# A change to a kernel

A Trainium2 kernel in Tile. Each change is traced through the code before it is run; then its result is given, and at the end why.

## The inputs

From the reference program:

~~~python
D_MODEL = 1024
BATCH = 1
SEQ = 1024
DEPTH = 1
DEC_BATCH = 8
DEC_SEQ = 4
PAST_LEN = 4096
PAGE_SIZE = 128
N_HEADS_A = 8
N_KV_A = 2
HD_A = 64
GROUP_A = N_HEADS_A // N_KV_A
WINDOW = 128
BLOCK = WINDOW
ROPE_THETA = 500000.0
ROPE_DIM = HD_A // 4
N_HEADS_R = 4
DK_R = 128
DV_R = 256
RET_CHUNK = 128
RET_THETA = 10000.0
D_FF = 3 * D_MODEL
CONV_W = 3
EPS = 1e-6
NEG_INF = -1e30
Q_A = N_HEADS_A * HD_A
KV_A = N_KV_A * HD_A
QK_R = N_HEADS_R * DK_R
V_R = N_HEADS_R * DV_R
D_IN = Q_A + 2 * KV_A + 2 * QK_R + 2 * V_R + 2 * D_MODEL
kernel_name = 'hybrid_swa_sink_retention_convffn_step'
_drawn_inputs = setup_inputs
def setup_inputs(seed: int = 0) -> dict:
    key = jax.random.key(seed)
    ks = jax.random.split(key, 20)
    F2 = 2 * D_FF
    def nrm(k, shape, scale):
        return jax.random.normal(k, shape, jnp.float32) * scale
    return {
        'x_prompt': nrm(ks[0], (BATCH, SEQ, D_MODEL), 1.0),
        'x_sample': nrm(ks[1], (DEC_BATCH, DEC_SEQ, D_MODEL), 1.0),
        'cache_k': nrm(ks[2], (DEPTH, DEC_BATCH, WINDOW, N_KV_A, HD_A), 1.0),
        'cache_v': nrm(ks[3], (DEPTH, DEC_BATCH, WINDOW, N_KV_A, HD_A), 1.0),
        'state_ret': nrm(ks[4], (DEPTH, DEC_BATCH, N_HEADS_R, DK_R, DV_R), 0.3),
        'state_conv': nrm(ks[5], (DEPTH, DEC_BATCH, CONV_W - 1, F2), 1.0),
        'w_in': nrm(ks[6], (DEPTH, D_MODEL, D_IN), D_MODEL ** -0.5),
        'attn_sinks': nrm(ks[7], (DEPTH, N_HEADS_A), 0.5),
        'w_a_proj': nrm(ks[8], (DEPTH, Q_A, D_MODEL), Q_A ** -0.5),
        'w_r_proj': nrm(ks[9], (DEPTH, V_R, D_MODEL), V_R ** -0.5),
        'w_o': nrm(ks[10], (DEPTH, D_MODEL, D_MODEL), D_MODEL ** -0.5),
        'g_pre_mix': 1.0 + nrm(ks[11], (DEPTH, D_MODEL), 0.05),
        'g_post_mix': 1.0 + nrm(ks[12], (DEPTH, D_MODEL), 0.05),
        'g_pre_ffn': 1.0 + nrm(ks[13], (DEPTH, D_MODEL), 0.05),
        'g_post_ffn': 1.0 + nrm(ks[14], (DEPTH, D_MODEL), 0.05),
        'w_up': nrm(ks[15], (DEPTH, D_MODEL, F2), D_MODEL ** -0.5),
        'conv_w': nrm(ks[16], (DEPTH, CONV_W, F2), CONV_W ** -0.5),
        'conv_b': nrm(ks[17], (DEPTH, F2), 0.01),
        'w_down': nrm(ks[18], (DEPTH, D_FF, D_MODEL), D_FF ** -0.5),
    }
def setup_inputs(seed=0):
    import zlib
    import numpy as np
    out = dict(_drawn_inputs(seed))
    spreads = {}
    factors = {'attn_sinks': 22.64, 'conv_b': 6.899}
    for name, (base, spread) in spreads.items():
        noise = np.random.default_rng([zlib.crc32(name.encode()), seed]).standard_normal(out[name].shape)
        drawn = base * np.exp(spread * noise) if base else spread * noise
        out[name] = __import__('jax').numpy.asarray(drawn.astype(out[name].dtype))
    for name, factor in factors.items():
        out[name] = (out[name] * factor).astype(out[name].dtype)
    return out
~~~

## The kernel

This version passes the check below. Parts that the changes do not touch are left out, as marked.

~~~python
import itertools
import numpy as np
from contextlib import ExitStack
import concourse.bass as bass
import concourse.tile as tile
from concourse import mybir
from concourse.masks import make_identity
F32 = mybir.dt.float32
F32R = mybir.dt.float32r
U32 = mybir.dt.uint32
AF = mybir.ActivationFunctionType
ALU = mybir.AluOpType
AX = mybir.AxisListType
PSUM = bass.MemoryType.PSUM
DRAM = bass.MemoryType.DRAM
P = 128
D = 1024
KD = D // P
SEQ = 1024
NB = 8
DB, DS = 8, 4
NS = DB * DS
T = NS + SEQ
SMP = 8
CHUNKS = [(0, 288), (288, 384), (672, 384)]
CTILES = [(8, 0, 1), (2, 3, 4), (5, 6, 7)]
LCHUNKS = [(0, 416), (416, 384), (800, 256)]
LTILES = [(8, 0, 1, 2), (3, 4, 5), (6, 7)]
PAST = 4096
DFF = 3072
F2 = 2 * DFF
NPAIR = DFF // P
SLICE = 4
EPS = 1e-6
NEG = -1e30
Q0, K0, V0, QR0, KR0, VR0, GR0, GA0, GM0 = (
    0, 512, 640, 768, 1280, 1792, 2816, 3840, 4864)
GAMMA = [1.0 - 2.0 ** (-5 - h) for h in range(4)]
DK_SCALE = 128.0 ** -0.5
def rows(tt):
    return NS if tt == SMP else P
def cols(tt):
    return slice(0, NS) if tt == SMP else slice(NS + P * tt, NS + P * tt + P)
def constants():
    f = np.float32
    pos = np.concatenate([np.tile(PAST + np.arange(DS), DB), np.arange(SEQ)]).astype(f)
    half = 8
    inv = (f(1) / np.power(500000.0, np.arange(half) / half).astype(f)).astype(f)
    ang = (pos[None, :] * inv[:, None]).astype(f)
    ca, sa = np.cos(ang).astype(f), np.sin(ang).astype(f)
    acos, asin = np.concatenate([ca, ca]), np.concatenate([-sa, sa])
    lin = np.concatenate([np.arange(63, dtype=f) * f(1 / 63), np.ones(1, f)])
    ang = (f(1) / np.power(1e4, lin.astype(np.float64)).astype(f)).astype(f)
    ang = np.repeat(ang, 2)
    th = (pos[None, :] * ang[:, None]).astype(f)
    rcos, rsin = np.cos(th).astype(f), np.sin(th).astype(f)
    rsin[0::2] *= f(-1)
    i = np.arange(P)
    up = np.zeros((P, 2, P), np.uint32)
    up[:, :, :] = (i[None, None, :] > i[:, None, None])
    tri = np.zeros((P, 1, P), f)
    tri[:, 0, :] = i[:, None] <= i[None, :]
    smask = np.full((P, T), NEG, f)
    dmask = np.zeros((P, 4, 2, P), f)
    oeps = np.ones((P, 2, 4), f)
    kdec = np.zeros((P, 2, 4), f)
    bm = np.zeros((P, DB), f)
    for b in range(DB):
        for t in range(DS):
            for g in range(4):
                r = g * NS + b * DS + t
                smask[r, b * P + t + 1:(b + 1) * P] = 0
                smask[r, DB * P + DS * b:DB * P + DS * b + t + 1] = 0
                bm[r, b] = 1
    for h in range(4):
        g = np.float64(GAMMA[h])
        dmask[:, h, 0, :] = np.where(i[:, None] <= i[None, :],
                                     (g ** -(i + 1.0) * DK_SCALE)[:, None], 0)
        oeps[:, 0, h] = EPS * g ** (-2.0 * (i + 1.0))
        kdec[:, 0, h] = g ** (127.0 - i) * DK_SCALE
        t = i % DS
        oeps[:, 1, h] = EPS * g ** (-2.0 * (t + 1.0))
        kdec[:, 1, h] = g ** (3.0 - t) * DK_SCALE
        for r in range(P):
            j = r % NS
            dmask[r, h, 1, j:(j // DS + 1) * DS] = g ** -(j % DS + 1.0) * DK_SCALE
    return dict(acos=acos, asin=asin, rcos=rcos, rsin=rsin, up=up, tri=tri, smask=smask,
                dmask=dmask, oeps=oeps, kdec=kdec, bm=bm)
A_SHUF = [i + 8 if i < 8 else (i - 8 if i < 16 else i) for i in range(32)]
R_SHUF = [i ^ 1 for i in range(32)]
NPRE = 3
N_T = 16
NGA = 2
NGR = 4
NG1 = 1
NLAST = 2
A11, A12, A22, S1, S2, S3, S4 = range(7)
PORD = (A11, A12, S2, S3, A22, S1, S4)
HW = T // 4
ROWS_A22 = [(0, NS), (NS, P), (NS + P, HW - NS - P), (2 * HW + 8, P), (2 * HW + 8 + P, P)]
ROWS_S4 = [(HW, P), (HW + P, P), (2 * HW - 8, 16)]
LASTP = [(0, 136, [(3 * HW, 8), (3 * HW + 8, P)]), (136, 128, [(3 * HW + 136, P)])]
NU = 6 * DB
UW = NU + 2 + SEQ
def trunk(ctx, tc, I, O):
    nc = tc.nc
    mult, add, sub = ALU.mult, ALU.add, ALU.subtract
    V, S, G, TE = nc.vector, nc.scalar, nc.gpsimd, nc.tensor
    ld, st = nc.sync, nc.gpsimd
    def pool(name, bufs=1, stack=None, side="right", **kw):
        if stack is not None:
            kw.update(side=side, reuse_waits="tile")
        return (stack or ctx).enter_context(tc.tile_pool(name=name, bufs=bufs, **kw))
    w_in, w_up, w_down = I["w_in"][0], I["w_up"][0], I["w_down"][0]
    w_o, w_a, w_r = I["w_o"][0], I["w_a_proj"][0], I["w_r_proj"][0]
    xp, xs_in = I["x_prompt"][0], I["x_sample"].rearrange("b t d -> (b t) d")
    dram = pool("dram", space=DRAM)
    gm_d = dram.tile([2 * KD, P, T], F32, name="gm_d")
    a_d = dram.tile([KD, P, T], F32, name="a_d")
    z_d = dram.tile([4, P, 7, 2, HW], F32, name="z_d")
    r_d = dram.tile([4, 1, P, KD, 2 * P], F32, name="r_d")
    new_d = dram.tile([2, NS, P], F32, name="new_d")
    qk_d = dram.tile([4, 2, P, T], F32, name="qk_d")
    gr_d = dram.tile([4, 2, P, T], F32, name="gr_d")
    b12_d = dram.tile([2, P, 4, HW], F32, name="b12_d")
    v_d = dram.tile([4, NB + 1, P, 256], F32, name="v_d")
    x2_d = dram.tile([NB + 1, P, D], F32, name="x2_d")
    h_d = dram.tile([NPAIR, P, T], F32, name="h_d")
    t_d = dram.tile([NPAIR // 2, P, 4, 2, HW], F32, name="t_d")
    s_d = dram.tile([4, 3, P, KD, 2 * P], F32, name="s_d")
    cst = pool("cst")
    sml = pool("sml", 4)
    wraw = pool("wraw", 2)
    wsp = pool("wsp", 3)
    x_stack, t_stack, ps_stack, tr_stack, at_stack = (ExitStack() for _ in range(5))
    xpool = pool("xpool", stack=x_stack, side="left")
    tpool = pool("tpool", N_T, stack=t_stack, side="left")
    def ppool(name, bufs, stack):
        return pool(name, bufs, stack=stack, side="left", space=PSUM)
    def small_pools():
        return [ppool(n, b, ps_stack) for n, b in (("pmm", 2), ("pa", 3), ("pb", 2), ("pc1", 1))]
    pmm, pa, pb, pc1 = small_pools()
    def TT(name, shape=(P, T), dt=F32):
        return tpool.tile(list(shape), dt, name=name, tag="T")
    gt_stack, rt_stack, ph_stack = ExitStack(), ExitStack(), ExitStack()
    gpool = pool("gpool", 2, stack=gt_stack)
    rpool = pool("rpool", 3, stack=rt_stack)
    def RT(name):
        return rpool.tile([P, 384], F32, name=name, tag="rope")
    def GT(name):
        return gpool.tile([P, 384], F32, name=name, tag="stage")
    def pin(ins):
        tc.keep_in_program_order(ins)
    PIN = [False]
    def pinned(ins):
        if PIN[0]:
            pin(ins)
    def psum(pl, tag, dt=F32):
        return pl.tile([P, 512], dt, name="ps_" + tag, tag=tag)
    def ps_mm():
        return psum(pmm, "mm")
    def ps_a(dt=F32):
        return psum(pa, "a", dt)
    def ps_b(dt=F32):
        return psum(pb, "b", dt)
    def ps_c(dt=F32):
        return psum(pc1, "c", dt)
    def ps_8(j=0):
        return psum(p8, "mt"[j])
    def ps_t():
        return ps_8(1)
    ident = cst.tile([P, P], F32, name="ident")
    make_identity(nc, ident)
    mhalf = cst.tile([P, 16], F32, name="mhalf")
    G.memset(mhalf, -0.5)
    X = (xpool.tile([P, KD, T], F32R, name="xh"), xpool.tile([P, KD, T], F32R, name="xl"))
    def f32(ap):
        return ap.bitcast(F32)
    def ew(eng, out, in0, in1, op):
        if eng is V:
            pinned(V.scalar_tensor_tensor(out=out, in0=in0, scalar=1.0, in1=in1, op0=mult, op1=op))
        else:
            eng.tensor_tensor(out=out, in0=in0, in1=in1, op=op)
    def split(hi, lo, src, eng=None):
        pinned(S.copy(out=hi, in_=src))
        ew(eng or V, lo, src, f32(hi), sub)
    def weights(k, n, parts, where=None, eng=None, later=None):
        raw = wraw.tile([P, k, n], F32, name="w_raw", tag="raw")
        for dst, src in parts:
            ld.dma_start(out=dst(raw), in_=src)
        if where is not None:
            tag = {"tag": "T"} if where is tpool else {"bufs": 2}
            hi = where.tile([P, k, n], F32R, name="w_hiT", **tag)
            lo = where.tile([P, k, n], F32R, name="w_loT", **tag)
        else:
            hi = wsp.tile([P, k, n], F32R, name="w_hi", tag="hi")
            lo = wsp.tile([P, k, n], F32R, name="w_lo", tag="lo")
        if later is not None:
            later.append(lambda: pinned(S.copy(out=hi, in_=raw)))
            later.append(lambda: ew(eng or V, lo, raw, f32(hi), sub))
            return hi, lo
        S.copy(out=hi, in_=raw)
        ew(eng or V, lo, raw, f32(hi), sub)
        return hi, lo
    def wcols(w, c0, n, r0=0, k=KD, **kw):
        src = w[r0:r0 + k * P, c0:c0 + n].rearrange("(k p) n -> p k n", p=P)
        return weights(k, n, [(lambda r: r, src)], **kw)
    def mm3(ps, wh, wl, xh, xl, start, stop, **kw):
        TE.matmul(ps, wh, xh, start=start, stop=False, **kw)
        TE.matmul(ps, wh, xl, start=False, stop=False, **kw)
        TE.matmul(ps, wl, xh, start=False, stop=stop, **kw)
    def sample_cols(t):
        for i in range(2):
            G.tensor_copy(out=t[:, :, NS * i:NS * i + NS], in_=X[i][:, :, 0:NS])
    def actX(k, c0, n):
        return X[0][:, k, c0:c0 + n], X[1][:, k, c0:c0 + n]
    def gemm_chunk(w, act, c0, n, nk=KD, n0=0, ps=None):
        wh, wl = w
        ps = ps_mm() if ps is None else ps
        for k in range(nk):
            xh, xl = act(k, c0, n)
            mm3(ps[:, :n], wh[:, k, n0:n0 + P], wl[:, k, n0:n0 + P], xh, xl, k == 0, k == nk - 1)
        return ps[:, :n]
    def gemm(w, act, evac, nk=KD, n0=0):
        for ci, (c0, n) in enumerate(CHUNKS):
            evac(ci, c0, n, gemm_chunk(w, act, c0, n, nk, n0))
    def rsqrt_mean(ss, n, r, c, eps=EPS):
        ms = sml.tile([P, 16], F32, name="ms")
        pinned(V.tensor_scalar(out=ms[:r, :c], in0=ss, scalar1=1.0 / n, scalar2=eps, op0=mult, op1=add))
        rs = sml.tile([P, 16], F32, name="rs")
        G.tensor_tensor(out=rs[:r, :c], in0=ms[:r, :c], in1=mhalf[:r, :c], op=ALU.pow)
        return rs[:r, :c]
    def quad_sums(w, d, m, pt, kk, q):
        q = q[:, :, :2 * P]
        for u in range(2):
            r0, c0 = 1024 * pt + 512 * kk, (m + 4 * u) * P
            pin(ld.dma_start(out=q[:, :, u * P:u * P + P],
                             in_=w[r0:r0 + 512, c0:c0 + P].rearrange("(k p) n -> p k n", p=P)))
        a11, a12, a21, a22 = (q[:, r::2, u * P:u * P + P] for u in range(2) for r in range(2))
        ew(V, a22, a21, a22, add)
        ew(V, a21, a11, a21, sub)
        ew(V, a11, a22, a11, sub)
        ew(V, a12, a12, a11, sub)
        st.dma_start(out=d[m, pt, :, 4 * kk:4 * kk + 4], in_=q)
    def down_sums(n, q):
        quad_sums(w_down, s_d, n // 6, n // 2 % 3, n % 2, q)
    def quad_weights(raw, w, d, p, c, pt):
        for e in range(2):
            m = 2 * c + e
            if p in (A11, A12, A22):
                v = w[1024 * pt:1024 * pt + 1024].rearrange("(k r p) n -> r p k n", r=2, p=P)
                src = v[p != A11, :, :, (m + 4 * (p == A22)) * P:(m + 4 * (p == A22) + 1) * P]
            else:
                r, u = {S2: (0, 0), S4: (1, 0), S3: (0, 1), S1: (1, 1)}[p]
                src = d[m, pt, :, r::2, u * P:u * P + P]
            ld.dma_start(out=raw[:, 4 * e:4 * e + 4], in_=src)
        hi = wsp.tile([P, KD, P], F32R, name="w_hi", tag="hi")
        lo = wsp.tile([P, KD, P], F32R, name="w_lo", tag="lo")
        split(hi, lo, raw)
        return hi, lo
    NSPL = [0]
    wx = {}
    def w_split(src, eng):
        NSPL[0] += 1
        if NSPL[0] % 7 == 0:
            t = wx["sum"].tile([P, 8, P], F32R, name="w7x")
        else:
            t = wsp.tile([P, 8, P], F32R, name="w7", tag=("hi", "lo")[NSPL[0] % 7 % 2])
        S.copy(out=t[:, 0:4], in_=src)
        ew(eng, t[:, 4:8], src, f32(t)[:, 0:4], sub)
        return t
    NRAW = [0]
    def pair_weights(w, c0, c1):
        r = []
        for c in (c0, c1):
            NRAW[0] += 1
            raw = (wx["raw"] if NRAW[0] % 3 == 0 else wraw).tile([P, KD, P], F32, name="w_raw", tag="raw")
            ld.dma_start(out=raw, in_=w[:, c:c + P].rearrange("(k p) n -> p k n", p=P))
            r.append(raw)
        return r[0][:, 0:4], r[0][:, 4:8], r[1][:, 0:4], r[1][:, 4:8]
    def pair_split(ws):
        a11, a12, a21, a22 = ws
        s1, s2 = [wx["sum"].tile([P, 4, P], F32, name="s%d" % q) for q in range(2)]
# ... lines 284 to 294 left out
    def quad(j, r, half, a, b):
        c = (2 * j + half) * HW
        return [f32(x)[:, 4 * r:4 * r + 4, c + a:c + b] for x in X]
    def combos(j, a, b, tiles):
        b11, b12, b21, b22 = (quad(j, r, half, a, b) for r in range(2) for half in range(2))
        t2, t3, t = [x[:, :, a:b] for x in tiles]
        ew(V, t3, b22[0], b12[0], sub)
        ew(V, t, b22[1], b12[1], sub)
        ew(V, t3, t3, t, add)
        ew(V, t2, t3, b11[0], add)
        ew(V, t2, t2, b11[1], add)
        ew(V, t, b21[0], t2, sub)
        ew(V, t, t, b21[1], add)
    def t1(j, out, t2, eng):
        b22 = quad(j, 1, 1, 0, HW)
        ew(eng, out, b22[0], t2, sub)
        ew(eng, out, out, b22[1], add)
    def b12_X(j):
        c = (2 * j + 1) * HW
        return X[0][:, 0:4, c:c + HW], X[1][:, 0:4, c:c + HW]
    def xop(ex, p, j, k):
        if (p, j) in ex:
            return ex[p, j][0][:, k], ex[p, j][1][:, k]
        r, half = {A11: (0, 0), A12: (1, 0), S1: (0, 1), S4: (1, 1)}[p]
        c = (2 * j + half) * HW
        return X[0][:, 4 * r + k, c:c + HW], X[1][:, 4 * r + k, c:c + HW]
    def seven(ws, ex, bank, dst, evict, after=None, prime=False):
        banks = {}
        def product(p, j, t):
            b, first = {A11: (0, True), A12: (0, False), S2: (1, False), S3: (1, False),
                        A22: (1, False), S1: (2, True), S4: (2, False)}[p]
            if (j, b) not in banks:
                banks[j, b] = bank(j, b)[:, :HW]
                if b == 1:
                    if prime:
                        TE.matmul(banks[j, 1], t[:, 0], xop(ex, p, j, 0)[0], start=True, stop=True)
                    S.copy(out=banks[j, 1], in_=banks[j, 0])
            ps = banks[j, b]
            for k in range(4):
                xh, xl = xop(ex, p, j, k)
                mm3(ps, t[:, k], t[:, 4 + k], xh, xl, first and k == 0, k == 3,
                    skip_group_check=not first)
            c12, c22 = dst(0, j, 1), dst(1, j, 1)
            if p == S2:
                S.copy(out=c12, in_=ps)
            elif p == A12:
                evict(0, j, 0, ps)
            elif p == S3:
                S.copy(out=c22, in_=ps)
                V.tensor_tensor(out=c22, in0=banks[j, 2], in1=c22, op=add)
            elif p == A22:
                evict(1, j, 0, ps)
            elif p == S4:
                V.tensor_tensor(out=c12, in0=ps, in1=c12, op=add)
        for p, t in zip((A11, S1, S2, A12, S3, A22, S4), ws):
            for j in range(2):
                product(p, j, t)
            if after is not None:
                after(p)
    def project_v(h, xs8, eng):
        wv = [wcols(w_in, VR0 + 256 * h, 256, 512 * i, 4) for i in range(2)]
        for tt in list(range(NB)) + [SMP]:
            ps = ps_mm()[:, :256]
            c = cols(tt)
# ... lines 359 to 367 left out
            if tt == SMP:
                S.copy(out=t, in_=ps[32:64])
                V.tensor_tensor(out=t, in0=ps[0:32], in1=t, op=add)
            elif eng is V:
                V.tensor_copy(out=t, in_=ps)
            else:
                S.copy(out=t, in_=ps)
            st.dma_start(out=v_d[h, tt, :rows(tt)], in_=t)
    def load_x(dst, tt):
        return ld.dma_start(out=dst, in_=xs_in if tt == SMP else xp[tt * P:(tt + 1) * P, :])
    def to_X(src, tt, psf, qs=None):
        n, c = rows(tt), cols(tt)
        per = min(KD, 512 // n)
        for q in range(KD // per) if qs is None else qs:
            ps = psf()
            for k in range(per):
                TE.transpose(ps[:, k * n:(k + 1) * n],
                             src[:, (per * q + k) * P:(per * q + k + 1) * P], ident[:n, :n])
            v = ps[:, :per * n].rearrange("p (k t) -> p k t", k=per)
            split(X[0][:, per * q:per * q + per, c], X[1][:, per * q:per * q + per, c], v)
    def bcast(vec, name):
        t = TT(name, (P, D))
        ld.dma_start(out=t, in_=vec.partition_broadcast(P))
        return t
    def rope(ps, c0, n, mask, cosT, sinT, out):
        sh = RT("sh")
        V.stream_shuffle(sh[:, :n], ps, mask)
        t1 = RT("t1") if out is None else out
        V.tensor_tensor(out=t1[:, :n], in0=ps, in1=cosT[:, c0:c0 + n], op=mult)
        V.tensor_tensor(out=sh[:, :n], in0=sh[:, :n], in1=sinT[:, c0:c0 + n], op=mult)
        V.tensor_tensor(out=t1[:, :n], in0=t1[:, :n], in1=sh[:, :n], op=add)
        return t1[:, :n]
    def norm_load(tt):
        xt = (TT("xt", (P, D)) if tt in (SMP, 0, 1) else p0.tile([P, D], F32, name="xt", bufs=2))[:rows(tt)]
        pin(load_x(xt, tt))
        return xt
    def norm_square(xt):
        n = xt.shape[0]
        xn = p0.tile([P, D], F32, name="xn", bufs=3)[:n]
        ss = sml.tile([P, 1], F32, name="ss")[:n]
        pinned(S.activation(xn, xt, AF.Square, accum_out=ss))
        return xn, ss
    def norm_scale(xn, xt, r, g, n=slice(0, D)):
        pinned(V.scalar_tensor_tensor(out=xn[:, n], in0=xt[:, n], scalar=r, in1=g, op0=mult, op1=mult))
    def norm_in(tt, xt=None):
        n = rows(tt)
        xt = norm_load(tt) if xt is None else xt
        xn, ss = norm_square(xt)
        norm_scale(xn, xt, rsqrt_mean(ss, D, n, 1), g_pre[:n])
        PIN[0] = False
        to_X(xn, tt, ps_a)
    attp = pool("attp", 1, stack=at_stack)
    p0 = pool("p0", 1, stack=ph_stack)
    g_row = p0.tile([1, D], F32, name="g_row")
    one = p0.tile([1, P], F32, name="one")
# ... lines 423 to 426 left out
    g_pre = p0.tile([P, D], F32, name="g_pre")
# ... lines 428 to 431 left out
    kv8 = attp.tile([P, 2, 2, P], F32, name="kv8")
    kT8 = attp.tile([P, NS], F32, name="kT8")
    qs8 = attp.tile([P, 2, 4, NS], F32, name="qs8")
# ... lines 435 to 469 left out
    def q_weights(j, **kw):
        def src(c0):
            return w_in[:, c0:c0 + 64].rearrange("(k p) n -> p k n", p=P)
        return weights(KD, P, [(lambda r: r[:, :, 0:64], src(64 * j)),
                               (lambda r: r[:, :, 64:128], src(256 + 64 * j))], **kw)
    def ev_q(j):
        def ev(ci, c0, n, ps):
            t = rope(ps, c0, n, A_SHUF, acos, asin, None)
            for v in range(2):
                a, b = halves[v], halves[1 - v]
                q = qS[j][v]
                S.activation(q[a, c0:c0 + n], t[a], AF.Copy, scale=0.125)
                V.scalar_tensor_tensor(out=q[b, c0:c0 + n], in0=t[a], scalar=0.125,
                                       in1=f32(q[a, c0:c0 + n]), op0=mult, op1=sub)
                if ci == 0:
                    S.activation(qs8[a, v, j, :], t[a, 0:NS], AF.Copy, scale=0.125)
        return ev
    def ev_gm(m):
        def ev(ci, c0, n, ps):
            t = GT("gstage")[:, :n]
            S.copy(out=t, in_=ps)
            st.dma_start(out=gm_d[m, :, c0:c0 + n], in_=t)
        return ev
# ... lines 493 to 506 left out
    def gain(hf):
        pin(S.copy(out=g_pre[:, hs[hf]], in_=gps[hf]))
# ... lines 509 to 540 left out
    def AT(name, shape, dt=F32, **kw):
        return ap.tile(list(shape), dt, name=name, **kw)
# ... lines 543 to 565 left out
    def attn_pair(jp, blk):
# ... lines 567 to 581 left out
        negm = sml.tile([P, 4], F32, name="negm")
        V.tensor_reduce(out=negm, in_=comb, axis=AX.X, op=ALU.max, negate=True)
        den = sml.tile([P, 4], F32, name="den")
# ... lines 585 to 597 left out
            for s in range(2):
                V.tensor_tensor(out=pc[:, s], in0=f32(ph[:, s]), in1=tri.broadcast_to([P, 4, P]), op=mult)
        po = ps_c().rearrange("p (v g q) -> p v g q", v=2, g=2)
        tmp = AT("pvt", (P, 2, P))
        for v in range(2):
            ops = [(vS[v][:, blk - 1, :], ph), (dS[v][:, blk - 1, :], pc)] if blk else [(vS[v][:, 0, :], ph)]
            for i, (w, pr) in enumerate(ops):
                for s in range(2):
                    TE.matmul(po[:, v], w, pr[:, s, 2 * v:2 * v + 2, :],
                              start=i == 0 and s == 0, stop=i == len(ops) - 1 and s == 1)
            a, b = halves[v], halves[1 - v]
            S.copy(out=tmp[a], in_=po[b, v])
            V.tensor_tensor(out=tmp[a], in0=po[a, v], in1=tmp[a], op=add)
        for jj in range(2):
            split(qS[2 * jp + jj][0][:, c], qS[2 * jp + jj][1][:, c], tmp[:, jj])
    for j in range(2, 4):
        qS.append([TT("qS%d%d" % (j, v), dt=F32R) for v in range(2)])
    for blk in range(NB):
        attn_pair(0, blk)
    for m in range(NG1):
        gemm(wcols(w_in, GA0 + m * P, P), actX, ev_gm(m))
    for j in (2, 3):
        gemm(q_weights(j), actX, ev_q(j))
    for blk in range(NB):
        attn_pair(1, blk)
    for m in range(NG1, NGA):
        gemm(wcols(w_in, GA0 + m * P, P), actX, ev_gm(m))
    smask, cvt, ckT = TT("smask"), TT("cvt", (P, DB, P)), TT("ckT", (P, DB * P))
    ld.dma_start(out=smask, in_=I["smask"])
    ld.dma_start(out=cvt, in_=I["cache_v"][0].rearrange("b r k d -> r b (k d)"))
    ld.dma_start(out=ckT, in_=I["ckT"])
    o8 = AT("o8", (P, P), tag="o8")
    pT9 = AT("pT9", (P, P), tag="pvt")
    G.memset(pT9, 0.0)
    for v in range(2):
        sc = TT("sc", (P, T + 1))
        lq = qs8[:, v].rearrange("p g t -> p (g t)")
        for c0, n, rhs in ((0, 512, ckT[:, 0:512]), (512, 512, ckT[:, 512:]), (SEQ, NS, kT8)):
            ps = ps_a()
            TE.matmul(ps[:, :n], lq, rhs, start=True, stop=True)
            V.tensor_tensor(out=sc[:, c0:c0 + n], in0=ps[:, :n], in1=smask[:, c0:c0 + n], op=add)
        G.tensor_copy(out=sc[:, T:], in_=sinkc[:, v:v + 1])
        negm = sml.tile([P, 1], F32, name="negm8")
        V.tensor_reduce(out=negm, in_=sc, axis=AX.X, op=ALU.max, negate=True)
        den = sml.tile([P, 4], F32, name="den")[:, :1]
        S.activation(sc, sc, AF.Exp, bias=negm, accum_out=den)
        V.reciprocal(out=den, in_=den)
        V.tensor_scalar(out=sc, in0=sc, scalar1=den, scalar2=None, op0=mult)
        pT = AT("pT", (P, DB, P), tag="pc", bufs=2)
        for q in range(2):
            ps = ps_b()
            for i in range(4):
                TE.transpose(ps[:, i * P:(i + 1) * P], sc[:, (4 * q + i) * P:(4 * q + i + 1) * P], ident)
            S.copy(out=pT[:, 4 * q:4 * q + 4, :], in_=ps.rearrange("p (b q) -> p b q", q=P))
        ps = ps_b()
        TE.transpose(ps[:NS, :P], sc[:, SEQ:T], ident)
        S.copy(out=pT9[:NS, :], in_=ps[:NS, :P])
        a = halves[v]
        po = ps_c()
        for b in range(DB):
            TE.matmul(po[a, :P], cvt[:, b, a], pT[:, b, :], start=b == 0, stop=False)
        TE.matmul(po[a, :P], kv8[:, 1, 1, a], pT9, start=False, stop=True)
        S.copy(out=o8[a], in_=po[a, :P])
    for j in range(4):
        split(qS[j][0][:, 0:NS], qS[j][1][:, 0:NS], o8[:, NS * j:NS * j + NS])
    x8v = AT("x8v", (P, KD, 2 * NS), F32R, tag="ph", bufs=2)
    sample_cols(x8v)
    for h in range(2):
        project_v(h, x8v, V)
    ph_stack.close()
    at_stack.close()
    p2 = pool("p2", 1, stack=ph_stack)
    wx["sum"] = wx["raw"] = p2
    def SG(name):
        return p2.tile([P, T], F32, name=name, tag="stg", bufs=5)
    def quarters(t):
        return t.rearrange("p (k x) -> p k x", k=4)
    rcos, rsin = TT("rcos"), TT("rsin")
    ld.dma_start(out=rcos, in_=I["rcos"])
    ld.dma_start(out=rsin, in_=I["rsin"])
    def actA(k, c0, n):
        return qS[k][0][:, c0:c0 + n], qS[k][1][:, c0:c0 + n]
    def attn_proj(mm):
        def src(r0):
            return w_a[r0:r0 + 256, 256 * mm:256 * mm + 256].rearrange("(g d) n -> d g n", d=64)
        w = weights(4, 256, [(lambda r: r[0:64], src(0)), (lambda r: r[64:128], src(256))])
        for half in range(2):
            m = 2 * mm + half
            gt = SG("gm")
            if m < NGA:
                ld.dma_start(out=gt, in_=gm_d[m])
                S.activation(gt, gt, AF.Sigmoid)
            for c0, n in CHUNKS[1:] + CHUNKS[:1]:
                ps = gemm_chunk(w, actA, c0, n, 4, half * P)
                if m < NGA:
                    V.tensor_tensor(out=gt[:, c0:c0 + n], in0=ps, in1=gt[:, c0:c0 + n], op=mult)
                else:
                    S.copy(out=gt[:, c0:c0 + n], in_=ps)
            st.dma_start(out=(a_d if m < NGA else gm_d)[m], in_=gt)
    ex1 = {}
    def x_sums(j):
        b12 = b12_X(j)
        sv = quarters(SG("sv"))
        ew(V, sv, f32(b12[0]), f32(b12[1]), add)
        st.dma_start(out=b12_d[j], in_=sv)
        t2, t3, t = tiles = [quarters(SG("ts")) for _ in range(3)]
        combos(j, 0, HW, tiles)
        u1 = quarters(SG("ts"))
        t1(j, u1, t2, V)
        split(*b12, u1)
        for p, src in ((S2, t2), (S3, t3), (A22, t)):
            ex1[p, j] = [TT("ex", (P, 4, HW), F32R) for _ in range(2)]
            split(*ex1[p, j], src)
    attn_proj(0)
    attn_proj(1)
    x_sums(0)
    attn_proj(2)
    attn_proj(3)
    x_sums(1)
    ps_stack.close()
    p6 = ppool("p6", 1, ps_stack)
    def in_bank(j, b):
        return psum(p6, "j%db%d" % (j, b))
    def post_qk(h):
        def post(out):
            for i, o in enumerate(out):
                sh = SG("sh")
                V.stream_shuffle(sh, o, R_SHUF)
                ew(V, o, o, rcos, mult)
                ew(V, sh, sh, rsin, mult)
                ew(V, o, o, sh, add)
                st.dma_start(out=qk_d[h, i], in_=o)
        return post
    def post_gate(h):
        def post(out):
            for e, o in enumerate(out):
                S.activation(o, o, AF.Silu)
                st.dma_start(out=gr_d[h, e], in_=o)
        return post
    def post_ga(m0):
        def post(out):
            for m, o in enumerate(out, m0):
                y = SG("ya")
                ld.dma_start(out=y, in_=gm_d[m])
                S.activation(o, o, AF.Sigmoid)
                ew(V, o, o, y, mult)
                st.dma_start(out=a_d[m], in_=o)
        return post
    def post_gm(m0):
        def post(out):
            for m, o in enumerate(out, m0):
                st.dma_start(out=gm_d[KD + m], in_=o)
        return post
    pairs = []
    for h in range(4):
        pairs += [(QR0 + P * h, KR0 + P * h, post_qk(h)),
                  (GR0 + 256 * h, GR0 + 256 * h + P, post_gate(h))]
    pairs += [(GA0 + m * P, GA0 + m * P + P, post_ga(m)) for m in range(NGA, KD, 2)]
    pairs += [(GM0 + m * P, GM0 + m * P + P, post_gm(m)) for m in range(0, NGR, 2)]
    def in_ahead(n):
        ws = pair_split(pair_weights(w_in, *pairs[n][:2]))
        return itertools.chain([next(ws) for _ in range(NPRE)], ws)
    def in_pair(ws, first):
        out = [SG("pair") for _ in range(2)]
        def dst(u, j, half):
            c = (2 * j + half) * HW
            return out[u][:, c:c + HW]
        seven(ws, ex1, in_bank, dst, lambda u, j, half, ps: S.copy(out=dst(u, j, half), in_=ps),
              prime=first)
        return out
    ws = in_ahead(0)
    for n, (_, _, post) in enumerate(pairs):
        out = in_pair(ws, n == 0)
        if n + 1 < len(pairs):
            ws = in_ahead(n + 1)
        post(out)
        if n < 8:
            quad_sums(w_r, r_d, n // 2, 0, n % 2, quarters(SG("q")))
        elif n < 12:
            down_sums(12 + n, quarters(SG("q")))
    for j in range(2):
        sv = quarters(SG("sv"))
        ld.dma_start(out=sv, in_=b12_d[j])
        split(*b12_X(j), sv)
    ps_stack.close()
    pmm, pa, pb, pc1 = small_pools()
    for nm in "kv":
        pin(st.dma_start(out=O[nm + "_sample"][0].rearrange("b r k d -> b r (k d)")[:, 0:P - DS, :],
                         in_=I["cache_" + nm][0].rearrange("b r k d -> b r (k d)")[:, DS:P, :]))
    ph_stack.close()
    rp = pool("rp", 1, stack=ph_stack)
    def ST(name, shape, dt=F32, **kw):
        return rp.tile(list(shape), dt, name=name, **kw)
    oeps = ST("oeps", (P, 2, 4))
    kdec = ST("kdec", (P, 2, 4))
    bm = ST("bm", (P, DB))
    for nm, t in (("oeps", oeps), ("kdec", kdec), ("bm", bm)):
        ld.dma_start(out=t, in_=I[nm])
    xs8 = ST("xs8", (P, KD, 2 * NS), F32R)
    sample_cols(xs8)
    q8 = ST("q8", (P, 2 * NS * (DB + 1)), F32R)
    G.memset(f32(q8), 0.0)
    QD = 2 * NS + DS
    q8d = [q8[:, NS * i:NS * i + QD * DB].rearrange("p (b x) -> p b x", x=QD)[:, :, 0:DS]
           for i in range(2)]
    def rep(a):
        return a.rearrange("p (o t) -> p o t", o=1).broadcast_to([P, 4, NS])
    def halves_of(t):
        return t.rearrange("p (j x c) -> p j x c", j=2, x=2)
    def z_sums(h, z, j):
        (b11, b12), (b21, b22) = ([halves_of(t)[:, j, x] for x in range(2)] for t in z)
        t1, t2, t3, t4 = (q[:, i] for q in (TT("zt", (P, 4, HW)),) for i in range(4))
        ew(V, t1, b12, b11, sub)
        ew(V, t3, b22, b12, sub)
        ew(V, t2, b22, t1, sub)
        ew(V, t4, b21, t2, sub)
        for i, t in enumerate((t1, t2, t3, t4)):
            st.dma_start(out=z_d[h, :, 3 + i, j], in_=t)
    gates = {}
    def ret_head(h):
        gL, gS = float(GAMMA[h] ** 128), float(GAMMA[h] ** 4)
        dm = ST("dm", (P, 2, P), bufs=2)
        ld.dma_start(out=dm, in_=I["dmask"][:, h])
        qr, kr = TT("qr"), TT("kr")
        for i, t in enumerate((qr, kr)):
            ld.dma_start(out=t, in_=qk_d[h, i])
        r8 = ST("r8", (P, 2, P), bufs=2)
        for i, t in enumerate((qr, kr)):
            S.copy(out=r8[:, i, :].rearrange("p (o t) -> p o t", o=4), in_=rep(t[:, 0:NS]))
        gt = gates[h] = [TT("gate%d" % e) for e in range(2)]
        for e in range(2):
            ld.dma_start(out=gt[e], in_=gr_d[h, e])
        def finish(o, tt):
            n, c = rows(tt), cols(tt)
            ssq = sml.tile([P, 1], F32, name="ss")[:n]
            junk = ST("junk_r", (P, 256), mybir.dt.bfloat16)[:n]
            S.activation(junk, o, AF.Square, accum_out=ssq)
            r = rsqrt_mean(ssq, 256, n, 1, oeps[:n, int(tt == SMP), h:h + 1])
            src, o = o, ST("o", (P, 256), tag="o", bufs=3)[:n]
            V.tensor_scalar(out=o, in0=src, scalar1=r, scalar2=None, op0=mult)
            ps = ps_c()
            for e in range(2):
                TE.transpose(ps[:, e * P:e * P + n], o[:, e * P:(e + 1) * P], ident[:n, :n])
            for e in range(2):
                V.tensor_tensor(out=gt[e][:, c], in0=ps[:, e * P:e * P + n], in1=gt[e][:, c], op=mult)
        vs = ST("vs8", (P, 256), tag="o", bufs=3)[:NS]
        ld.dma_start(out=vs, in_=v_d[h, SMP, :NS])
        v8 = ST("v8", (P, 256), F32R, bufs=2)
        S.copy(out=v8[0:32], in_=vs)
        S.copy(out=v8[64:96], in_=vs)
        V.tensor_tensor(out=v8[32:64], in0=vs, in1=f32(v8)[0:32], op=sub)
        V.tensor_tensor(out=v8[96:128], in0=vs, in1=f32(v8)[0:32], op=sub)
        ps = ps_a()
        TE.matmul(ps[:, :P], r8[:, 1, :], r8[:, 0, :], start=True, stop=True)
        TE.transpose(ps[:, P:2 * P], r8[:, 1, :], ident)
        t8 = ST("t8", (P, 2, P), tag="o", bufs=3)
        V.tensor_tensor(out=t8[:, 0], in0=ps[:, :P], in1=dm[:, 1], op=mult)
        S.mul(t8[:, 1], ps[:, P:2 * P], kdec[:, 1, h:h + 1])
        h8 = ST("h8", (P, 2, P), F32R)
        S.copy(out=h8[:, 0:2], in_=t8)
        V.tensor_tensor(out=h8[64:, 0:2], in0=t8[64:], in1=f32(h8)[64:, 0:2], op=sub)
        split(*q8d, r8[:, 0, 0:NS].rearrange("p (b t) -> p b t", t=DS))
        po = ps_b()[:2 * NS, :256]
        TE.matmul(po, h8[:, 0, 0:2 * NS], v8, start=True, stop=False)
        for bb in range(0, DB, 4):
            s0 = TT("s0", (P, 4, 256))
            ld.dma_start(out=s0, in_=I["state_ret"][0, bb:bb + 4, h].rearrange("b k e -> k b e"))
            s0s = [TT("s0s", (P, 4, 256), F32R) for _ in range(2)]
            split(*s0s, s0)
            for b in range(4):
                q = q8[:, 2 * NS * (bb + b):2 * NS * (bb + b + 1)]
                for s in range(2):
                    TE.matmul(po, q, s0s[s][:, b], start=False, stop=bb + b == DB - 1 and s == 1)
            for b2 in range(0, 4, 2):
                pk = ps_a()
                for b in range(2):
                    kb = ST("kb", (P, P), F32R, bufs=2)
                    V.tensor_scalar(out=kb, in0=f32(h8)[:, 1], scalar1=bm[:, bb + b2 + b:bb + b2 + b + 1],
                                    scalar2=None, op0=mult)
                    TE.matmul(pk[:, 256 * b:256 * b + 256], kb, v8, start=True, stop=True)
                sb = s0[:, b2:b2 + 2]
                V.scalar_tensor_tensor(out=sb, in0=sb, scalar=gS,
                                       in1=pk.rearrange("p (b e) -> p b e", b=2), op0=mult, op1=add)
            st.dma_start(out=O["ret_sample"][0, bb:bb + 4, h].rearrange("b k e -> k b e"), in_=s0)
        os8 = ST("os8", (P, 256), tag="o", bufs=3)[:NS]
        S.copy(out=os8, in_=po[NS:2 * NS])
        V.tensor_tensor(out=os8, in0=po[0:NS], in1=os8, op=add)
        finish(os8, SMP)
        yield
        state = sts = None
        for tt in range(NB):
            c = cols(tt)
            vt = TT("vt", (P, 4, 256), F32R)
            raw, vh, vl = f32(vt)[:, 2], vt[:, 0], vt[:, 1]
            ld.dma_start(out=raw, in_=v_d[h, tt])
            split(vh, vl, raw)
            ps = ps_a()
            TE.matmul(ps[:, :P], kr[:, c], qr[:, c], start=True, stop=True)
            TE.transpose(ps[:, P:2 * P], kr[:, c], ident)
            s32 = ST("s32", (P, P), bufs=2)
            V.tensor_tensor(out=s32, in0=ps[:, :P], in1=dm[:, 0], op=mult)
            sT = ST("sT", (P, 2, P), F32R, bufs=2)
            split(sT[:, 0], sT[:, 1], s32)
            kt = ST("kt", (P, 2, P), F32R, bufs=2)
            S.mul(kt[:, 0], ps[:, P:2 * P], kdec[:, 0, h:h + 1])
            V.scalar_tensor_tensor(out=kt[:, 1], in0=ps[:, P:2 * P], scalar=kdec[:, 0, h:h + 1],
                                   in1=f32(kt)[:, 0], op0=mult, op1=sub)
            po = ps_b()[:, :256]
            mm3(po, sT[:, 0], sT[:, 1], vh, vl, True, tt == 0)
            if tt:
                qs = ST("qs", (P, 2, P), F32R, bufs=2)
                split(qs[:, 0], qs[:, 1], qr[:, c])
                mm3(po, qs[:, 0], qs[:, 1], sts[:, 0], sts[:, 1], False, True)
            pk = ps_a()[:, :256]
            mm3(pk, kt[:, 0], kt[:, 1], vh, vl, True, True)
            ns_ = ST("state", (P, 256), bufs=4)
            if tt:
                V.scalar_tensor_tensor(out=ns_, in0=state, scalar=gL, in1=pk, op0=mult, op1=add)
            else:
                V.tensor_copy(out=ns_, in_=pk)
            state = ns_
            if tt < NB - 1:
                sts = ST("sts", (P, 2, 256), F32R, bufs=2)
                split(sts[:, 0], sts[:, 1], state)
            else:
                st.dma_start(out=O["ret_prompt"][0, 0, h], in_=state)
            finish(po, tt)
            if tt in (4, NB - 1):
                z_sums(h, gt, tt // 5)
            yield
        he, ho = (halves_of(t) for t in gt)
        if h < 3:
            st.dma_start(out=z_d[h, :, 0], in_=he[:, :, 0])
            st.dma_start(out=z_d[h, :, 1], in_=ho[:, :, 0])
        st.dma_start(out=z_d[h, :, 2], in_=ho[:, :, 1])
    for h in (0, 2):
        both = [ret_head(h), ret_head(h + 1)]
        for _ in range(NB + 2):
            for g in both:
                next(g, None)
        if h == 0:
            for v in (2, 3):
                project_v(v, xs8, S)
    ZP = [(r, j, half) for j in range(2) for half in range(2) for r in range(2)]
    ZN = [0, 1, 2, 3, 4, 5, 6, 7, 0, 1, 2, 3, 6, 7]
    def z_place(n):
        r, j, half = ZP[ZN[n]]
        c = (2 * j + half) * HW
        return [x[:, 4 * r:4 * r + 4, c:c + HW] for x in X]
    def load_z(n, raw):
        if n >= 2 * len(PORD):
            return
        p, j = PORD[n // 2], n % 2
        op = {A11: 0, A12: 1, S4: 2, S1: 3, S2: 4, S3: 5, A22: 6}[p]
        nk = 3 if p in (A11, A12) else 4
        ins = st.dma_start(out=raw[:, :nk], in_=z_d[:nk, :, op, j].rearrange("k p c -> p k c"))
        if n < 4:
            pin(ins)
        split(*(x[:, :nk] for x in z_place(n)), raw[:, :nk])
        if nk == 3:
            split(*(x[:, 3] for x in z_place(n)), halves_of(gates[3][op])[:, j, 0])
    for m in range(NGR, KD - NLAST):
        gemm(wcols(w_in, GM0 + m * P, P), actX, ev_gm(KD + m))
    wlast = [wcols(w_in, GM0 + m * P, P) for m in range(KD - NLAST, KD)]
# ... lines 962 to 975 left out
    def load_zt(n):
        load_z(n, tr.tile([P, 4, HW], F32, name="t%d" % (n % 3)))
    for n in range(4, 8):
        load_zt(n)
    def merge(m, half):
        ga = [gpool.tile([P, 2, HW], F32, name=q) for q in ("g_in", "a_in")]
        for t, d in zip(ga, (gm_d[KD + m], a_d[m])):
            ld.dma_start(out=t, in_=halves_of(d)[:, :, half])
        S.activation(ga[0], ga[0], AF.Sigmoid)
        v = halves_of(Gr[m])[:, :, half]
        V.tensor_tensor(out=v, in0=v, in1=ga[0], op=mult)
        V.tensor_tensor(out=v, in0=v, in1=ga[1], op=add)
    def z_done(p, m, j, ps):
        c11, c12, c21, c22 = (halves_of(Gr[m + 4 * u])[:, j, x] for u in range(2) for x in range(2))
        if p == A11:
            S.copy(out=c22, in_=ps)
        elif p == A12:
            S.copy(out=c11, in_=ps)
        elif p == S2:
            V.tensor_tensor(out=c12, in0=ps, in1=c22, op=add)
        elif p in (S3, S1):
            V.tensor_tensor(out=c22, in0=ps, in1=c22, op=add)
        elif p == A22:
            V.tensor_tensor(out=c21, in0=ps, in1=c22, op=add)
        else:
# ... lines 1001 to 1004 left out
    def merged_to_X(half):
        for j in range(2):
            c = (2 * j + half) * HW
            for k in range(KD):
                split(X[0][:, k, c:c + HW], X[1][:, k, c:c + HW], Gr[k][:, c:c + HW])
    def z_weights(n):
        return quad_weights(wraw.tile([P, KD, P], F32, name="w_raw", tag="raw"), w_r, r_d, PORD[n // 2],
                            n % 2, 0)
    wo, zb = [], {}
    wnext = z_weights(0)
    for pi, p in enumerate(PORD):
        first = p not in (A12, S3, S4)
        for c in range(2):
            hi, lo = wnext
            if 2 * pi + c + 1 < 2 * len(PORD):
                wnext = z_weights(2 * pi + c + 1)
            for e in range(2):
# ... lines 1022 to 1043 left out
    raws = {j: [tr.tile([P, 4, HW], F32, name="t%d" % q) for q in range(3)] for j in range(1)}
    for tt in [0, 4, SMP, 1, 2, 3, 5, 6, 7]:
# ... lines 1046 to 1051 left out
        s2 = sml.tile([P, 2], F32, name="s2")[:r_]
# ... lines 1053 to 1077 left out
        s1 = sml.tile([P, 1], F32, name="ss")[:r_]
# ... lines 1079 to 1091 left out
    u3p.tile([P, 208], F32, name="below_u", bufs=1)
    fup = pool("fup", 2, stack=f_stack, side="left")
    ex = {(p, j): [e[:, i] for e in (epool.tile([P, 2, 4, HW], F32R, name="ex%d%d" % (p, j), tag="ex"),) for i in range(2)]
          for p, j in ((S2, 0), (S3, 0), (A22, 0), (S2, 1), (S3, 1), (A22, 1))}
    wx["sum"], wx["raw"] = wsum, u3p
    def extra(j, a, b):
        t2, t3, t = [x[:, :, a:b] for x in raws[j]]
        for p, src in ((S2, t2), (S3, t3), (A22, t)):
            split(ex[p, j][0][:, :, a:b], ex[p, j][1][:, :, a:b], src)
    fconst = fcp.tile([P, 1056], F32, name="fconst")
# ... lines 1102 to 1106 left out
    def smp(a):
        return a.rearrange("p (b t) -> p b t", t=DS)
    def u_dst(u, g, j, half):
        a = (2 * j + half) * HW
        return u[:, g, NU + 2 + max(a - NS, 0):NU + 2 + a + HW - NS]
    def u_tile(i):
        u = fup.tile([P, 2, UW], F32, name="u_ext")
        us = u[:, :, :NU].rearrange("p g (b x) -> p g b x", x=6)
        G.memset(u[:, :, NU:NU + 2], 0.0)
        for g in range(2):
            G.tensor_copy(out=us[:, g, :, 0:2], in_=csn[:, g, i, :].rearrange("p (b w) -> p b w", w=2))
        return u, us
    def evict(u, us, g, j, half, ps):
        if j == half == 0:
            S.copy(out=us[:, g, :, 2:6], in_=smp(ps[:, :NS]))
            ps = ps[:, NS:]
        S.copy(out=u_dst(u, g, j, half), in_=ps)
    ahead = {}
    def prepare(i):
        ws = pair_split(pair_weights(w_up, i * P, (NPAIR + i) * P))
        u, us = u_tile(i)
        ahead[i] = itertools.chain([next(ws) for _ in range(NPRE)], ws), u, us
    def pair(i):
        ws, u, us = ahead.pop(i)
        def after(p):
            for n in LOADS.get(p, ()):
                load_h(n)
        seven(ws, ex, lambda j, b: ps_8(j), lambda g, j, half: u_dst(u, g, j, half),
              lambda g, j, half, ps: evict(u, us, g, j, half, ps), after if i == NPAIR - 1 else None)
        return u, us
    XS = []
# ... lines 1138 to 1142 left out
    NH = 6 * len(PORD)
    def load_h(n):
# ... lines 1145 to 1154 left out
        raw = tr.tile([P, 4, HW], F32, name="t%d" % (n % 3))[:, :nk]
# ... lines 1156 to 1160 left out
    def conv(i, u, us):
# ... lines 1162 to 1165 left out
        for g in range(2):
            c = fp.tile([P, T], F32, name="c_out", bufs=3)
# ... lines 1168 to 1185 left out
        st.dma_start(out=h_d[i], in_=cs[1])
        g = hprev.pop()
        t23, t41 = (tr.tile([P, 4, HW], F32, name="t%d" % q) for q in range(2))
        ew(V, t41[:, 2:], g[:, :, 1], g[:, :, 0], sub)
# ... lines 1190 to 1195 left out
    def eight(i):
        u, us = u_tile(i)
        for g in range(2):
            w = wcols(w_up, (g * NPAIR + i) * P, P)
            for j in range(2):
                for half in range(2):
                    ps = gemm_chunk(w, actX, (2 * j + half) * HW, HW, ps=ps_8(j))
                    evict(u, us, g, j, half, ps)
        return u, us
    plain = [eight(0)]
    extra(0, 0, HW)
    raws[1] = [tr.tile([P, 4, HW], F32, name="t%d" % q) for q in range(3)]
    tmp = fp.tile([P, T], F32, name="c_out", bufs=3).rearrange("p (k x) -> p k x", k=4)
# ... lines 1209 to 1216 left out
    LOADS = {A11: (0, 1), S1: (2, 3), A12: (4, 5), S4: (6, 7)}
# ... lines 1218 to 1220 left out
    for i in range(len(plain), NPAIR):
# ... lines 1222 to 1227 left out
        if i < NPAIR - 2:
            down_sums(i - 2, tr.tile([P, 4, HW], F32, name="t2"))
        done = u
    def down_weights(p, c, pt):
        raw = (wraw if p == A11 and c == 0 else fd).tile([P, KD, P], F32, name="w_raw", tag="raw", bufs=2 if p == A11 and c == 0 else 4)
        return quad_weights(raw, w_down, s_d, p, c, pt)
# ... lines 1234 to 1242 left out
    acc = {m: fd.tile([P, T], F32, name="acc%d" % m) for m in (4, 5, 6, 7, 0, 1, 2, 3)}
    def load_x2(r0, n):
        x2 = fd.tile([P, D], F32, name="x2", bufs=3)[:n]
        src = x2_d[SMP, :NS] if r0 == 0 else x2_d.rearrange("t p d -> (t p) d")[r0 - NS:r0 - NS + n]
        ld.dma_start(out=x2, in_=src)
        return x2
    def final(r0, n, x2, end=False):
        dst = ys if r0 == 0 else O["y_prompt"][0, r0 - NS:r0 - NS + n]
        y = fp.tile([P, D], F32, name="y", tag="c_out", bufs=3)[:n]
        s2 = sml.tile([P, 2], F32, name="s2")[:n]
# ... lines 1253 to 1272 left out
    def norm(n, end=False):
        for _ in range(n):
            i = rdone[0]
            rdone[0] += 1
            final(*rws[i], x2s[i], end)
            if i + 3 < len(rws):
                x2s.append(load_x2(*rws[i + 3]))
    def C(m, u, j, half):
        c = (2 * j + half) * HW
        return acc[m + 4 * u][:, c:c + HW]
    def finish(p, m, j, ps):
        c12, c22 = C(m, 0, j, 1), C(m, 1, j, 1)
        if p == A11:
            S.copy(out=c22, in_=ps)
        elif p == A12:
            S.copy(out=C(m, 0, j, 0), in_=ps)
        elif p == S2:
            V.tensor_tensor(out=c12, in0=ps, in1=c22, op=add)
        elif p in (S3, S1):
            V.tensor_tensor(out=c22, in0=ps, in1=c22, op=add)
        elif p == A22:
            V.tensor_tensor(out=C(m, 1, j, 0), in0=ps, in1=c22, op=add)
        if p in (S1, S4):
# ... lines 1296 to 1313 left out
    for pi, p in enumerate(PORD[:-1]):
        if p == A22:
            g_pf = fd.tile([P, D], F32, name="g_pf")
            ld.dma_start(out=g_pf, in_=I["g_post_ffn"][0].partition_broadcast(P))
            x2s += [load_x2(*r) for r in rws[:3]]
        for c in range(2):
            for pt in range(3):
                products(p, c, pt, range(2), w=wfirst.pop(0) if wfirst else None)
                for j in range(2 if c else 0):
                    load_h(6 * pi + 2 * pt + j + 8)
            if p == S1:
                norm(2)
    for j in range(2):
        for c in range(2):
# ... lines 1328 to 1331 left out
            if j == c == 0:
                norm(1)
            elif j == 0:
                norm(1)
            else:
                norm(2)
    ws = [products(S4, 1, pt, (1,), (0,)) for pt in range(3)]
    for a, n, r in LASTP:
# ... lines 1340 to 1342 left out
        V.tensor_tensor(out=c12, in0=banks[1, 1, 1], in1=c12, op=add)
        norm(len(r), end=True)
    fr_stack.close()
    tr_stack.close()
# ... lines 1347 to 1349 left out
_INS = ["x_prompt", "x_sample", "cache_k", "cache_v", "state_ret", "state_conv", "w_in",
        "attn_sinks", "w_a_proj", "w_r_proj", "w_o", "g_pre_mix", "g_post_mix", "g_pre_ffn",
        "g_post_ffn", "w_up", "conv_w", "conv_b", "w_down"]
_OUTS = [("y_prompt", (1, 1024, 1024)), ("y_sample", (8, 4, 1024)),
# ... lines 1354 to 1357 left out
def build(arrays):
    import concourse.bacc as bacc
    nc = bacc.Bacc("TRN2", target_bir_lowering=False, num_devices=1)
    ins = {k: nc.dram_tensor("in_" + k, a.shape, mybir.dt.from_np(a.dtype),
                             kind="ExternalInput").ap() for k, a in arrays.items()}
    outs = {k: nc.dram_tensor("out_" + k, s, F32, kind="ExternalOutput").ap() for k, s in _OUTS}
    with tile.TileContext(nc, schedule_with_timeline_sim=True) as tc:
        with ExitStack() as ctx:
            trunk(ctx, tc, ins, outs)
    return nc
def lay_in(inputs):
    a = {k: np.ascontiguousarray(inputs[k]) for k in _INS}
    w = np.concatenate([a.pop("conv_w")[0], a.pop("conv_b")])
    a["cwT"] = np.ascontiguousarray(w.reshape(4, 2, NPAIR, P).transpose(3, 1, 0, 2).reshape(P, 192))
    c = a.pop("state_conv")[0].reshape(2 * DB, 2, NPAIR, P)
    a["ctxT"] = np.ascontiguousarray(c.transpose(3, 1, 2, 0).reshape(P, 768))
    a["ckT"] = np.ascontiguousarray(a["cache_k"][0].transpose(2, 3, 0, 1).reshape(P, DB * P))
    a.update(constants())
    return a
def lay_out(got):
    got["conv_prompt"] = got["conv_pT"].reshape(P, 2, F2 // P).transpose(1, 2, 0).reshape(1, 1, 2, F2)
    got["conv_sample"] = (got["conv_sT"].reshape(P, F2 // P, 2 * DB).transpose(2, 1, 0)
                          .reshape(1, DB, 2, F2))
    return tuple(np.ascontiguousarray(got[k]) for k in
                 ("y_prompt", "y_sample", "k_prompt", "v_prompt", "ret_prompt", "conv_prompt",
                  "k_sample", "v_sample", "ret_sample", "conv_sample"))
def kernel(**inputs):
    from concourse.bass_utils import run_bass_kernel_spmd
    arrays = lay_in(inputs)
    nc = build(arrays)
    r = run_bass_kernel_spmd(nc, [{"in_" + k: a for k, a in arrays.items()}], core_ids=[0])
    return lay_out({k: r.results[0]["out_" + k] for k, _ in _OUTS})
~~~

## The check

Each version is built for the chip and then run in the instruction-level simulator with its race detector on. The run must end, and the outputs must be finite and agree with the reference within bounds. A version can fail by a data race, a semaphore race, a deadlock, NaN or inf, wrong values, a read of memory that it has not written, or a refusal by the build. The simulator fills memory that was never written with NaN and refuses most reads of bytes that still belong to an earlier tile. Tile gives a tile its slot at its first write; tiles of one tag take their slots in the order in which the code first writes them, while other ready work may be reordered; a deadlock over slots is found when the kernel is built.

## Change 1, to the kernel above

~~~diff
--- before.py
+++ after.py
@@ -90,9 +90,9 @@
 R_SHUF = [i ^ 1 for i in range(32)]
 NPRE = 3
 N_T = 16
-NGA = 2
-NGR = 4
-NG1 = 1
+NGA = 6
+NGR = 0
+NG1 = 3
 NLAST = 2
 A11, A12, A22, S1, S2, S3, S4 = range(7)
 PORD = (A11, A12, S2, S3, A22, S1, S4)
@@ -765,16 +765,19 @@
         seven(ws, ex1, in_bank, dst, lambda u, j, half, ps: S.copy(out=dst(u, j, half), in_=ps),
               prime=first)
         return out
+    sums = list(range(12))
     ws = in_ahead(0)
     for n, (_, _, post) in enumerate(pairs):
         out = in_pair(ws, n == 0)
         if n + 1 < len(pairs):
             ws = in_ahead(n + 1)
         post(out)
-        if n < 8:
-            quad_sums(w_r, r_d, n // 2, 0, n % 2, quarters(SG("q")))
-        elif n < 12:
-            down_sums(12 + n, quarters(SG("q")))
+        for _ in range(-(-len(sums) // (len(pairs) - n))):
+            k = sums.pop(0)
+            if k < 8:
+                quad_sums(w_r, r_d, k // 2, 0, k % 2, quarters(SG("q")))
+            else:
+                down_sums(12 + k, quarters(SG("q")))
     for j in range(2):
         sv = quarters(SG("sv"))
         ld.dma_start(out=sv, in_=b12_d[j])
~~~

### Trace

1. Hunk 1: `NGA` 2→6, `NGR` 4→0, `NG1` 1→3. They touch the `gm_d` and `a_d` slabs, the length of `pairs`, and the `gemm` calls in attention and before `wlast`. Hunk 2 adds the list `sums` of 12 entries. Hunk 2 also replaces the tests `n < 8` and `n < 12` by a loop that pops from `sums`. It touches `SG("q")` (tag "stg", 5 slots of `p2`), `r_d`, `s_d` and the pinned loads on sync.

2. Length of `pairs`. The head loop gives 8. `range(NGA, KD, 2)` is range(6, 8, 2), one entry, `post_ga(6)`. `range(0, NGR, 2)` is empty. The total is 9, against 8+3+2 = 13 before. `in_ahead(n + 1)` is guarded by `n + 1 < len(pairs)`, so the last call is `in_ahead(8)`, made at n = 7.

3. Does the popping loop run all 12 sums without popping an empty list?
   - n=0: ceil(12/9) = 2, leaves 10.
   - n=1: ceil(10/8) = 2, leaves 8.
   - n=2: ceil(8/7) = 2, leaves 6.
   - n=3: ceil(6/6) = 1, leaves 5. n=4 to 8 take one each: ceil(5/5) down to ceil(1/1).

   The range is evaluated once per n, before any pop. The sum is 6+6 = 12, so the list ends empty exactly at the last pair.

4. Are the same sums written? For k = 0..7 the call is `quad_sums(w_r, r_d, k // 2, 0, k % 2, ...)`, so m = 0..3 with kk = 0, 1: the whole of `r_d`. For k = 8..11 the call is `down_sums(12 + k)`, numbers 20..23, as n = 8..11 gave. The printed later call `down_sums(i - 2)` with `i < NPAIR - 2` ends at i = 21, number 19. Its first trips depend partly on unprinted lines, and the change does not move the boundary 19/20. The slabs `z_weights` and `down_weights` read therefore keep their writers.

5. Slots of "stg" at n = 0. `in_pair` takes 2, `post_qk` takes 2 `sh`, and the sums take 2 `q`: six tiles over 5 slots. Could the sixth wait on something later? The first `out` tile is last read by `st.dma_start(out=qk_d[h, i], in_=o)`, which the code writes before the sums. Its release needs the copies and adds in `seven`, the shuffle, three vector operations and that store, all written before the sums. At n = 1, `post_gate` takes none, giving 4 tiles. At n = 8, `post_ga` takes 2 `ya` and one `q`, giving 5. The following `sv` tiles wait only for instructions already written. No cycle appears over this tag.

6. The new back-to-back `quad_sums` puts 4 pinned loads on sync instead of 2. Can they block a load whose completion they need? The loads of `in_ahead(n + 1)` precede them in code, and their raw slots are freed by splits inside `seven` of pair n, also earlier. The loads of `in_ahead(n + 2)` come after and feed none of the sums. Within each sum, both loads fill one tile before the five `ew` operations, and the store reads the result. Tile orders these through the tile accesses, so the second `q` does not overwrite a store's source.

7. GA slabs. Attention runs `range(NG1)` = 0..2 and `range(NG1, NGA)` = 3..5, so `gm_d[0..5]` hold raw gates. `attn_proj` with mm = 0..3 makes m = 0..7. For m < 6 it loads `gm_d[m]`, applies Sigmoid, multiplies and writes `a_d[m]`. For m = 6, 7 it writes the ungated projection to `gm_d[m]`. Then `post_ga(6)` loads `gm_d[6]` and `gm_d[7]`, multiplies by the sigmoid of the pair outputs at `GA0 + 6 * P` and `GA0 + 7 * P`, and writes `a_d[6..7]`. All eight `a_d` slabs have one writer each, before `merge`.

8. Is X intact for the added GA work? The gemms for m = 1..5 that move earlier read `actX` in attention, before `x_sums` rewrites `b12_X(j)`. Those reads are tile accesses, so the `split(*b12, u1)` writes wait for them. Each gemm uses `ps_mm`, tag "mm", and `GT`, tag "stage", both in pools open there.

9. GM slabs. `for m in range(NGR, KD - NLAST)` is now m = 0..5, and `ev_gm(KD + m)` writes `gm_d[8..13]`. `wlast` covers m = 6, 7, whose consumer lies in left-out lines and is unchanged. Before, 8..11 came from `post_gm`; now no pair writes them and no slab is lost. What does X hold then? `split(*b12_X(j), sv)` restores both b12 quarters from `b12_d` after the pairs, and `project_v(v, xs8, S)` does not write X. The `load_z` definitions stand before the loop, but its printed calls come after. Thus the four moved columns see the original activation.

10. The gemm loop grows from 2 to 6 columns in the retention phase. Each `wcols` takes one "raw" and one "hi"/"lo", split at once and released by its three chunks. The pools `gpool`, `wraw`, `wsp` and `pmm` are the ones m = 4, 5 already used. Per column `CHUNKS` gives 3 groups of 24 matmuls with the first `start`, each at most 384 fp32, inside one bank.

11. Hidden counters. `NSPL` grows by 7 a pair: 63 instead of 91, both 0 modulo 7, so the `w7x`/"hi"/"lo" pattern in the FFN is unchanged if seven splits are made a pair, as the seven products demand. `NRAW` grows by 2 a pair: 18 instead of 26, that is 0 instead of 2 modulo 3. This does change which FFN raws come from `u3p`. Is that harmful?

12. Before, FFN raws ran 27 (u3p), 28, 29 (wraw), 30 (u3p), 31, 32 (wraw). Now they run 19, 20 (wraw), 21 (u3p), 22, 23 (wraw), 24 (u3p). It is the same period of three pairs, entered one pair type earlier. The all-`wraw` pair needs 2 slots, and `wraw` has 2. Does any other holder of `wraw` stand in its way? The raws of `eight(0)` are split at once in `wcols`. `down_weights` is defined only after the pair loop, so its loads follow the last pair's splits. If 22 pairs run, the last two raws are 61 and 62 (both wraw), against 69 (u3p) and 70 (wraw). The body of `pair_split` and the place of `prepare` are left out, and each of the three pair types occurred in the passing order. The residual risk is only at the first pair, where both raws wait on loads that are already consumed.

13. Numerics. GM columns 0..3 and GA columns 2..5 move from the seven-product scheme to direct `mm3` sums of three products, with no added cancellation. Values stay within what the other columns already met. No new operand form appears, so engine and memory rules are untouched.

14. Weighing: the slabs, counts, slots and X contents close, apart from what rests on left-out lines. The riskiest new effect is the shifted `NRAW` phase, held by `NRAW[0] % 3 == 0` keeping two of every three raws on the two `wraw` slots. The riskiest new access is the sixth "stg" tile, closed by the `qk_d` store written before it. The forecast is that the version passes.

Verdict before the run: it passes the check (chance of passing: 88 in 100).

### Result

The version passed the check.

## Why change 1 passed

A near version produced NaN or inf:

~~~text
NonfiniteError: s_d_69 has 32768 nan elements, 50%
~~~

From that version to this one:

~~~diff
--- before.py
+++ after.py
@@ -766,4 +766,5 @@
               prime=first)
         return out
+    sums = list(range(12))
     ws = in_ahead(0)
     for n, (_, _, post) in enumerate(pairs):
@@ -772,8 +773,10 @@
             ws = in_ahead(n + 1)
         post(out)
-        if n < 8:
-            quad_sums(w_r, r_d, n // 2, 0, n % 2, quarters(SG("q")))
-        elif n < 12:
-            down_sums(12 + n, quarters(SG("q")))
+        for _ in range(-(-len(sums) // (len(pairs) - n))):
+            k = sums.pop(0)
+            if k < 8:
+                quad_sums(w_r, r_d, k // 2, 0, k % 2, quarters(SG("q")))
+            else:
+                down_sums(12 + k, quarters(SG("q")))
     for j in range(2):
         sv = quarters(SG("sv"))
~~~

The place most easily broken is the coverage of `s_d`. With `NGA = 6` and `NGR = 0`, `pairs` has 8 + 1 + 0 = 9 entries. The near version keeps `elif n < 12: down_sums(12 + n, ...)`, so only n = 8 reaches it, and sum 20 is made. Sums 21, 22 and 23 have no printed writer, since `down_sums(i - 2)` under `i < NPAIR - 2` ends at 19.

By `n // 6, n // 2 % 3, n % 2`, sum 20 fills `s_d[3, 1]` at kk = 0 and sum 21 would fill kk = 1; sums 22 and 23 are `s_d[3, 2]`. A `quad_weights` load of `d[m, pt, :, r::2, ...]` takes 128 × 4 × 128 = 65536 elements, two of its four k-blocks from each kk half. For m = 3, pt = 1 the missing half is 32768 elements, 50%, exactly as the message prints. The message names `s_d_69` but no instruction, so this particular load is likely, not shown.

The deciding rule comes from the code: every slab that is read needs its writer. `range(-(-len(sums) // (len(pairs) - n)))` keeps it: at the last pair the divisor is 1, so the list empties whatever the length of `pairs`. Here the trips are 2, 2, 2 and then six of 1, in total 12. The earlier kernel was protected by its 13 pairs, which let n reach 11.

The trace in hindsight. The forecast was right. Steps 3 and 4 decided it: nine pairs still pop 12 sums, and `down_sums(12 + k)` for k = 8..11 gives the same numbers 20..23, with 19/20 as the boundary. Step 6 miscounts: the printed `quad_sums` has four `ew` operations between its loads and its store, not five; the ordering it argues from does not depend on the count. Step 11 rests on a guess about seven splits a pair, and steps 11 and 12 on the left-out `pair_split` and place of `prepare`. Step 14 ranked the `NRAW` phase and the sixth "stg" tile highest, while the near version's run shows that the sum coverage was the place that breaks. The pass settles for the build and the simulator the doubts about the `NRAW` phase and the "stg" slots; a chip was not run.

To carry over. When a change shortens a loop that also carries side work chosen by its index, count which side items still run and match each to the slab that a later load reads.
